# A change to a kernel

A Trainium2 kernel in raw Bass. Each change is traced through the code before it is run; then its result is given, and at the end why.

## The inputs

From the reference program:

~~~python
D_MODEL = 1024
BATCH = 1
SEQ = 512
DEPTH = 2
CHUNK = 64
LEFT_CHUNKS = 8
BAND_CHUNKS = LEFT_CHUNKS + 1
BAND_LEN = BAND_CHUNKS * CHUNK
HEAD_DIM = 64
MIX_A_WIDTH = D_MODEL // 2
MIX_B_WIDTH = D_MODEL - MIX_A_WIDTH
A_HEADS = MIX_A_WIDTH // HEAD_DIM
MAX_REL = 2 * CHUNK
SSM_GROUP = 16
SSM_GROUPS = MIX_B_WIDTH // SSM_GROUP
SSM_STATE = 64
DT_MIN = 1e-3
DT_MAX = 1e-1
C_WIDTH = D_MODEL
C_HEADS = C_WIDTH // HEAD_DIM
SB_BLOCK = 128
D_FF = -(-8 * D_MODEL // (3 * 256)) * 256
DEEPNORM_ALPHA = (2 * DEPTH) ** 0.25
DEEPNORM_BETA = (8 * DEPTH) ** -0.25
LN_EPS = 1e-5
N_EVEN = (DEPTH + 1) // 2
N_ODD = DEPTH // 2
EVEN_IN = 3 * MIX_A_WIDTH + MIX_B_WIDTH
ODD_IN = 3 * C_WIDTH
kernel_name = "hybrid_chunkattn_s5_stickbreak_deepnorm"
~~~

The reference program's inputs, by name, type and shape:

~~~text
x: float32 [1, 512, 1024]
even_w_in: float32 [1, 1024, 2048]
even_rel_bias: float32 [1, 8, 257]
ssm_lambda_re: float32 [1, 32, 64]
ssm_lambda_im: float32 [1, 32, 64]
ssm_b_re: float32 [1, 32, 64, 16]
ssm_b_im: float32 [1, 32, 64, 16]
ssm_c_re: float32 [1, 32, 16, 64]
ssm_c_im: float32 [1, 32, 16, 64]
ssm_d: float32 [1, 32, 16]
ssm_log_dt: float32 [1, 32]
ssm_glu_w: float32 [1, 512, 512]
ssm_glu_b: float32 [1, 512]
even_w_out: float32 [1, 1024, 1024]
odd_w_in: float32 [1, 1024, 3072]
odd_w_out: float32 [1, 1024, 1024]
ffn_w1: float32 [2, 1024, 2816]
ffn_w3: float32 [2, 1024, 2816]
ffn_w2: float32 [2, 2816, 1024]
ln_mix_g: float32 [2, 1024]
ln_mix_b: float32 [2, 1024]
ln_ffn_g: float32 [2, 1024]
ln_ffn_b: float32 [2, 1024]
~~~

## The kernel

This version passes the check below. Parts that the changes do not touch are left out, as marked.

~~~python
import math
from contextlib import ExitStack
import numpy as np
import concourse.bass as bass
from concourse import mybir
P = 128
D = 1024
S = 512
KT = D // P
NT = S // P
DFF = 2816
FT = DFF // P
WA = 512
AT = WA // P
# ... lines 15 to 20 left out
G, GI, PS = 32, 16, 64
PAIRS = G // 2
GQ = G // AT
PQ = PAIRS // AT
L = P // GI
NC = S // L
# ... lines 27 to 30 left out
WB = 1024
RAW = 3
WS = 5
# ... lines 34 to 39 left out
JOINED = 6
# ... lines 41 to 63 left out
def build(nc, x, even_w_in, rel, lam_re, lam_im, b_re, b_im, c_re, c_im, d_skip, log_dt, glu_w, glu_b,
          even_w_out, odd_w_in, odd_w_out, w1, w3, w2, ln_mix_g, ln_mix_b, ln_ffn_g, ln_ffn_b, out):
    loads, load_of, users = [], [], []
# ... lines 67 to 72 left out
    def tiles_of(w, r0, c0, cols, n):
        return w[r0:r0 + n * P, c0:c0 + cols].rearrange("(k p) n -> p k n", p=P)
    def row_tiles(w, r0, c0, cols):
        block_of(tiles_of(w, r0, c0, cols, WB // cols))
    ewi, ewo = even_w_in[0], even_w_out[0]
    owi, owo = odd_w_in[0], odd_w_out[0]
# ... lines 79 to 97 left out
    P1, P4, P2, P5, P6, P7, P3 = range(7)
    HALF0, HALF1, FULL = "half 0", "half 1", "full"
    BATCHES = JOINED // 2
    G_ORDER = [16, 17] + list(range(2 * JOINED, FREE_TILES)) + list(range(18, FT))
    G_PLAIN = len(G_ORDER)
# ... lines 103 to 110 left out
    UNITS = [[unit_of(name) for name in order.split()] + [(FULL, (j,)) for j in range(G_PLAIN - tail, G_PLAIN)]
             for order, tail in zip(OUT_ORDER, TAILS)]
    JOINT = [[unit for unit in row if unit[0] not in (HALF0, HALF1, FULL)] for row in UNITS]
    GS = 7 * BATCHES
    SUMS = ("3t", "1t", "2t", "4t"), ("1s", "3s", "N", "L")
    def ffn_blocks(layer):
# ... lines 117 to 125 left out
        for kind, part in UNITS[layer]:
# ... lines 127 to 136 left out
            elif kind in (P2, P4):
                if part not in lower_left:
                    lower_left[part] = len(loads)
                    loads.append(tiles_of(w2[layer], (JOINED + 2 * part) * P, 0, S, 2))
                    users.append([])
                users[lower_left[part]].append(len(load_of))
                load_of.append(lower_left[part])
            else:
# ... lines 145 to 152 stand in the diff
        feature_tile(owi, D + m * P)
    OOUT = len(load_of)
    for k in range(KT):
        row_tiles(owo, k * P, 0, D)
    ffn_blocks(1)
    NBLK = len(load_of)
    def passed(b):
        return sum(b >= f + 2 * FT for f in FFN)
    def paired(b):
        return any(f + PLAIN_BLOCKS <= b < f + 2 * FT for f in FFN)
    def ordinary(n):
        return n - 2 * SEVENS * passed(n)
    def slot(b):
        return (b + (PRODUCT_SLOTS - 2 * SEVENS) * passed(b)) % WS
    def raw_slot(b):
# ... lines 168 to 173 stand in the diff
        return out_first(layer) + len(UNITS[layer])
    def out_block(layer, kind, b):
        return out_first(layer) + UNITS[layer].index((kind, b))
    def joint_upto(layer, kind, b):
        return layer * GS + JOINT[layer].index((kind, b)) + 1
# ... lines 179 to 220 left out
    with ctx:
        base = 16512
        fence = ctx.enter_context(nc.sbuf_tensor("fence", [P, (229344 - base) // 4], F32))
        at = [base]
        def put(name, shape, dt=F32, off=None):
            o = at[0] if off is None else off
            t = nc.alloc_sbuf_tensor_at(name, shape, dt, offset=o)
            size = (4 * int(np.prod(shape[1:])) + 31) // 32 * 32
            if off is None:
                at[0] += size
            return t, o + size
        def fixed(name, shape, dt=F32):
            return put(name, shape, dt)[0]
        raw = fixed("raw", [P, RAW, WB])
        whi = fixed("whi", [P, WS, WB], F32R)
        wlo = fixed("wlo", [P, WS, WB], F32R)
        x_region = at[0]
        xhi = fixed("xhi", [P, KT, S], F32R)
        xlo = fixed("xlo", [P, KT, S], F32R)
        arena = at[0]
        t1, o = put("t1", [P, JOINED, S], F32, x_region)
        t2a, _ = put("t2a", [P, 2, S], F32, o)
        t3, o = put("t3", [P, JOINED, S], F32, x_region + 4 * S * KT)
        t2b, _ = put("t2b", [P, 2, S], F32, o)
        h = fixed("h", [P, NT, D])
        g_region = at[0]
# ... lines 247 to 249 left out
        g_full, _ = put("g_full", [P, FT, S], F32, g_region + 4 * FT * S)
# ... lines 251 to 254 left out
        t_full, _ = put("t_full", [P, 4, KT // 2, 2 * P], F32, o)
# ... lines 256 to 263 left out
        sg = fixed("sg", [P, 2, S])
# ... lines 265 to 316 left out
        y8, _ = put("y8", [P, L, GQ // 2 * GI], F32, e[0])
        uP = even("uP", [P, L, NC])
        kept, _ = put("kept", [P, S], F32, e[0])
# ... lines 320 to 338 left out
        assert o <= win_at + 4 * 4 * PQ * P
        ohi, o = put("ohi", [P, KT // 2, S], F32R, g_region)
        olo, o = put("olo", [P, KT // 2, S], F32R, o)
        oqk_hi, o = put("oqk_hi", [P, 2, 2, S], F32R, o)
        oqk_lo, o = put("oqk_lo", [P, 2, 2, S], F32R, o)
        ov, o = put("ov", [P, NT, D], F32, o)
        keep, o = put("keep", [P, 2, 2 * S], F32, o)
# ... lines 346 to 351 stand in the diff
        gk_dram = nc.dram_tensor("gk_scratch", (AT, P, P), F32, kind="Internal").ap()
        rel_dram = nc.dram_tensor("rel_scratch", (A_HEADS, 5 * P), F32, kind="Internal").ap()
        def sem(name):
            return ctx.enter_context(nc.semaphore(name))
        w_landed = [sem(f"w_landed{i}") for i in range(RAW)]
        w_hi, w_lo, w_used = sem("w_hi"), sem("w_lo"), sem("w_used")
        first_hi, first_lo = sem("first_hi"), sem("first_lo")
        x_landed = [sem(f"x_landed{i}") for i in range(NT)]
        lam_landed, b_landed, c_landed, rel_landed, glub_landed, d_landed = (
            sem(n) for n in ("lam_landed", "b_landed", "c_landed", "rel_landed", "glub_landed", "d_landed"))
        const_ready, const_zero = sem("const_ready"), sem("const_zero")
        turned, x_hi, x_ready = sem("turned"), sem("x_hi"), sem("x_ready")
        proj_out, v_out = sem("proj_out"), sem("v_out")
        dt_ready, m_ready, mag_ready, arg_ready, trig_ready, count_ready, ramp_ready, angle_done, angle_ready = (
            sem(n) for n in ("dt_ready", "m_ready", "mag_ready", "arg_ready", "trig_ready", "count_ready", "ramp_ready",
                             "angle_done", "angle_ready"))
        pl_ready, pl_turned, c_turned, par_out = (
            sem(n) for n in ("pl_ready", "pl_turned", "c_turned", "par_out"))
        u_stored, gk_stored, bd_ready = sem("u_stored"), sem("gk_stored"), sem("bd_ready")
        u_landed = [sem(f"u_landed{i}") for i in range(AT)]
        toep_landed = sem("toep_landed")
        wn_ready, cx_ready, gk_ready, xs_ready, decay_ready = (
            sem(n) for n in ("wn_ready", "cx_ready", "gk_ready", "xs_ready", "decay_ready"))
        ssm_done = sem("ssm_done")
        ssm_out = [sem(f"ssm_out{i}") for i in range(2)]
        tables_ready, pool_self = sem("tables_ready"), sem("pool_self")
        phases_ready = sem("phases_ready")
        relext_ready, rel_stored = sem("relext_ready"), sem("rel_stored")
        bias_landed = [sem(f"bias_landed{i}") for i in range(2)]
        s_done, s_biased, s_exp, p_ready, pt_done, pt_out, pv_done, ao_hi, ao_out = (
            sem(n) for n in ("s_done", "s_biased", "s_exp", "p_ready", "pt_done", "pt_out",
                             "pv_done", "ao_hi", "ao_out"))
        ao_kept = sem("ao_kept")
        y_gelu, y_hi, y_ready, glu_done, glu_sig, ob_ready, ob_hi, mix_b = (
            sem(n) for n in ("y_gelu", "y_hi", "y_ready", "glu_done", "glu_sig", "ob_ready", "ob_hi", "mix_b"))
        acc_half = sem("acc_half")
        acc_done, var_ready, std_ready, h_ready, h_last, lnp_landed, h_landed = (
            sem(n) for n in ("acc_done", "var_ready", "std_ready", "h_ready", "h_last", "lnp_landed", "h_landed"))
        silu_ready, g_ready, g_hi, g_lo = (sem(n) for n in ("silu_ready", "g_ready", "g_hi", "g_lo"))
        joint_hi, joint_lo, g_sum, t_sum, part_read = (
            sem(n) for n in ("joint_hi", "joint_lo", "g_sum", "t_sum", "part_read"))
        t_landed = [sem(f"t_landed{b}") for b in range(BATCHES)]
        x_sum, t_hi, t_lo = sem("x_sum"), sem("t_hi"), sem("t_lo")
# ... lines 395 to 401 stand in the diff
        omix_hi, omix = sem("omix_hi"), sem("omix")
        early_done, early_added = sem("early_done"), sem("early_added")
        dve_self, act_self = sem("dve_self"), sem("act_self")
        out_stored = sem("out_stored")
# ... lines 406 to 433 left out
        def run_ends(runs):
            return [m for m, _, end in runs if end == KT]
        EARLY_K = KT // 2
        MIX_AT = {6: 0, 9: 1, 12: 2, 15: 3, 20: 4, 21: 5, 23: 6}
        EARLY_AT = {20: (0, 1), 21: (2, 3), 22: (4, 5), 23: (6,), 24: (7,)}
        EARLY_BANK = (6, 7, 6, 7, 6, 6, 6, 7)
        def bank_added(i):
            return max([j + 1 for j in range(i) if EARLY_BANK[j] == EARLY_BANK[i]], default=0)
# ... lines 442 to 448 stand in the diff
            return [run for run in runs if run[0] < 2 * KT]
        def oqk_ends(n):
            return [m for m, _, end in oqk_runs(n) if end == KT]
        MAG_, AR_, AI_, F_, E_, _, TH8_, TURN8_ = range(8)
        def scratch(k):
            return ps[0:PAIRS, 6 + k // 4, k % 4 * P:(k % 4 + 1) * P]
        angles, turns = psf[:, 4 * S:4 * S + PAIRS * NC], psf[:, 0:PAIRS * NC]
# ... lines 456 to 467 left out
        def raw_of(b):
            if b < AT:
                return raw[:, raw_slot(b), :].rearrange("p (k g i) -> p k i g", k=KT, i=GI)
            return raw[:, raw_slot(b), :]
        def by_channel(w):
            return w.rearrange("p (k i g) -> p k i g", k=KT, i=GI)
# ... lines 474 to 485 left out
        def kept_of(i, part, parts=1):
# ... lines 487 to 500 left out
        def g_part(kind, b):
            if kind == P5:
                return gt[:, b % 2, :].rearrange("p (k n) -> p k n", k=2)
            k0 = 2 * b + (JOINED if kind in (P2, P4) else 0)
            return g_full[:, k0:k0 + 2, 2 * P * (kind in (P7, P4)):2 * P * (kind in (P7, P4)) + 2 * P]
        def joint_part(t, layer, kind, b):
            e = 2 * JOINT[layer].index((kind, b)) % (2 * JOINED)
# ... lines 508 to 513 stand in the diff
            eng = nc.sync
            issued = [0]
            def weights_upto(n):
                while issued[0] < len(loads) and users[issued[0]][0] < n:
                    r = issued[0]
                    b = users[r][0]
                    last = users[r - RAW][-1] if r >= RAW else -1
                    if last >= 0 and not paired(last):
                        sp_.wait_ge(w_lo, ordinary(last + 1))
                        for layer in range(2):
                            if out_first(layer) <= last < out_end(layer):
                                kind, part = UNITS[layer][last - out_first(layer)]
                                if kind == P1:
                                    sp_.wait_ge(t_sum, max(t_sum_upto(layer, f"{n}t{part}") for n in (1, 2)))
                                if kind in (P2, P4):
                                    sp_.wait_ge(t_sum, t_sum_upto(layer, f"4t{part}"))
                    if last >= 0 and paired(last):
                        layer = passed(last)
# ... lines 532 to 537 stand in the diff
                    issued[0] += 1
                    for layer in range(2):
                        if out_first(layer) <= b < out_end(layer):
# ... lines 541 to 546 stand in the diff
                    eng.dma_start(store[:, 2 * b:2 * b + 2, :], tiles_of(w2[layer], k0 * P, S, S, 2)).then_inc(t_landed[b], 16)
            xt = x[0].rearrange("(t p) d -> t p d", p=P)
            eng.dma_start(pl[:, 7, :], lam_re[0].rearrange("(a b) p -> a (b p)", b=2)).then_inc(lam_landed, 16)
            eng.dma_start(pl[:, 8, :], lam_im[0].rearrange("(a b) p -> a (b p)", b=2)).then_inc(lam_landed, 16)
# ... lines 551 to 573 left out
            def store_u(q):
                sp_.wait_ge(proj_out, q + 1)
# ... lines 576 to 661 left out
        def _(pool):
# ... lines 663 to 678 left out
            def first_lower(half):
                if half:
                    pool.wait_ge(w_hi, 1)
# ... lines 682 to 684 left out
                eng.tensor_tensor(by_channel(wlo[:, 0, :])[:, cols], raw_of(0)[:, cols],
                                  by_channel(whi[:, 0, :].bitcast(F32))[:, cols], ALU.subtract).then_inc(
                                      w_lo if half else first_lo, 1)
            def lower_upto(n):
                while split[0] < min(n, NBLK):
                    b = split[0]
                    pool.wait_ge(w_hi, ordinary(b + 1))
# ... lines 692 to 698 stand in the diff
                own[0] += 1
                ins.then_inc(pool_self, 1)
                pool.wait_ge(pool_self, own[0])
            def sum_of_products(o_, a, b, c, d, op, signal, value):
                n = int(np.prod(o_.shape[1:]))
                t0, t1 = (gt[:, k, 0:n].rearrange("p (a b c) -> p a b c", b=o_.shape[2], c=GI) for k in range(2))
# ... lines 705 to 707 left out
                eng.tensor_tensor(o_, t0, t1, op).then_inc(signal, 1)
# ... lines 709 to 718 left out
            def build_out(q, half):
# ... lines 720 to 722 left out
                lo = half * (L // 2)
# ... lines 724 to 756 left out
            def norm(n, f):
                lower_upto(f + 2)
            def plain_lowers(layer):
# ... lines 760 to 767 left out
                split[0] = out_end(layer)
            norm(0, FFN[0])
            plain_lowers(0)
            pool.wait_ge(g_ready, FT)
            pool.wait_ge(joint_lo, max(joint_upto(0, P5, b) for b in range(BATCHES)))
            pool.wait_ge(g_sum, max(g_sum_upto(0, f"N{b}") for b in range(BATCHES)))
            eng.memset(newest, 1.0).then_inc(const_zero, 1)
# ... lines 775 to 782 stand in the diff
                    lower_upto(min(OQK + m + WS + 1, OOUT + WS))
            lower_upto(OOUT + WS)
            norm(2, FFN[1])
            plain_lowers(1)
            norm(3, NBLK)
        @block.scalar
        def _(act):
# ... lines 790 to 792 left out
            def slot_free(b):
                if b >= WS and paired(b - WS):
                    layer = passed(b) - 1
                    act.wait_ge(half_used, layer * PRODUCTS + min(
                        PRODUCTS, 2 * (PRODUCT_SLOTS + b - FFN[layer] - 2 * FT + 1) - HALVES))
                elif b >= WS:
                    act.wait_ge(w_used, ordinary(b - WS + 1))
# ... lines 800 to 809 stand in the diff
                ins.then_inc(act_self, 1)
                act.wait_ge(act_self, own[0])
            def first_upper(half):
                if half == 0:
                    act.wait_ge(w_landed[0], 16)
                cols = slice(half * KT // 2, (half + 1) * KT // 2)
                eng.copy(by_channel(whi[:, 0, :])[:, cols], raw_of(0)[:, cols]).then_inc(w_hi if half else first_hi, 1)
            def upper_x(n, t):
                act.wait_ge(turned, NT * n + t + 1)
                c = turned_at(n, t)
                eng.copy(xhi[:, :, t * P:(t + 1) * P],
                         psf[:, c:c + D].rearrange("p (k n) -> p k n", k=KT)).then_inc(x_hi, 1)
# ... lines 822 to 837 left out
            def project_out(n, dst, scale=None):
                act.wait_ge(w_used, ordinary((n if n < AT else n + 4) + 1))
# ... lines 840 to 891 left out
            def qk_out(n):
# ... lines 893 to 977 left out
            def glu_gate(m):
                if m % 2:
                    act.wait_ge(w_used, ordinary(GLU + m // 2 + 1))
# ... lines 981 to 997 left out
            glu_upper(2)
            glu_upper(3)
            def norm(n, f):
# ... lines 1001 to 1017 stand in the diff
                def t_upper(j):
                    act.wait_ge(x_sum, 4 * layer + (0, 2, 1, 3)[j] + 1)
                    eng.copy(thi[:, j], t_full[:, j]).then_inc(t_hi, 1)
                def plain_gate(m):
                    c = layer * FT + m
                    act.wait_ge(w_used, ordinary(f + (2 * m if m < PLAIN else m + PLAIN) + 1))
                    if m >= 2:
                        act.wait_ge(g_ready, c - 1)
                    eng.activation(sg[:, m % 2, :], ps[:, 2 * (m % 2), :], ACT.Silu).then_inc(silu_ready, 1)
                def half_upper(s):
# ... lines 1028 to 1030 left out
                    if s < HALVES:
                        act.wait_ge(w_used, ordinary(last_plain + 1 - WS + s // 2 + 1))
                    else:
                        act.wait_ge(half_used, layer * PRODUCTS + s - HALVES + 1)
                    if p in SUM_ORDER:
                        act.wait_ge(w_sum, sums_upto(layer, i, {P5: P6, P6: P3}.get(p, p)))
                        src = ps[:, SUM_BANK[p], :] if p in SUM_BANK else own_sum(p)
                    else:
                        b_ = pair_block(layer, i, p == P4)
                        act.wait_ge(*landed(b_))
                        src = raw_part(b_, p != P1)
                    eng.copy(whi_half[:, half_slot(layer, s), :], src).then_inc(half_hi, 1)
                def keep_p1(i):
                    g = layer * SEVENS + i
                    act.wait_ge(half_used, products_upto(layer, i, P1))
# ... lines 1046 to 1059 left out
                def joint_upper(kind, b):
# ... lines 1061 to 1069 left out
                    hi = joint_part(gsh, layer, kind, b)
# ... lines 1071 to 1074 left out
                def out_upper(u):
                    kind, part = UNITS[layer][u]
                    b_ = out_first(layer) + u
# ... lines 1078 to 1132 left out
                rounded[0] = out_end(layer)
            for k in range(KT):
                upper_upto(EOUT + k)
            upper_upto(FFN[0])
            norm(0, FFN[0])
# ... lines 1138 to 1152 stand in the diff
                if n >= 2:
                    act.wait_ge(k_ready, segments_upto(n - 1))
                eng.activation(piece_cols(keep[:, n % 2], w), z_of(n), ACT.Sigmoid, scale=-1.0).then_inc(keep_ready, 1)
                act.wait_ge(keep_ready, n + 1)
# ... lines 1157 to 1164 left out
            def oqk_outs(n):
                act.wait_ge(w_used, ordinary(OQK + n + 1))
                if n >= 4 and n % 2 == 0:
                    act.wait_ge(z_done, 3 * (n // 2 - 1))
                hi = oqk_hi[:, n // 2 % 2, n % 2, :]
                if n % 2 == 0:
                    eng.mul(hi, ps[:, qk_bank(n), :], QSCALE).then_inc(qk_hi, 1)
                else:
                    eng.copy(hi, ps[:, qk_bank(n), :]).then_inc(qk_hi, 1)
            def pair_out(j):
# ... lines 1175 to 1177 left out
                eng.copy(sg[:, j % 2, :], ps[:, 7, :]).then_inc(o_out, 1)
            def mix_upper(j):
                act.wait_ge(o_out, j + 1)
                if j >= EARLY_K:
                    act.wait_ge(w_used, ordinary(OOUT))
# ... lines 1183 to 1208 left out
        def _(dve):
# ... lines 1210 to 1219 left out
            def tt(o_, a, b, op):
                return eng.tensor_tensor(o_, a, b, op)
# ... lines 1222 to 1228 left out
            def products4(a_r, a_i, b_r, b_i, n, shape, held=t4):
                v4 = [t[:, 0:n] if len(shape) == 1 else
# ... lines 1231 to 1236 left out
            def cmul(o_r, o_i, a_r, a_i, b_r, b_i, n, shape):
                v4 = products4(a_r, a_i, b_r, b_i, n, shape, table4)
# ... lines 1239 to 1373 left out
            def rotate(q, part):
# ... lines 1375 to 1398 left out
                if part == 2:
                    settle()
                    v4 = products4(zr[:], zi[:], fr_, fi_, PQ * NC, (PQ, NC))
# ... lines 1402 to 1490 left out
            def norm(n):
                dve.wait_ge(lnp_landed, 32 * (n + 1))
                def both(t):
                    return psf[:, 2 * t * S:2 * (t + 1) * S]
                def statistics(t):
                    def residual(o_, rows):
                        link(eng.scalar_tensor_tensor(out=o_, in0=rows, scalar=ALPHA if n == 0 else 1.0, in1=o_,
                                                      op0=ALU.mult, op1=ALU.add))
                    if t < NT - 1:
                        dve.wait_ge(acc_done, (NT - 1) * n + t + 1)
                        residual(both(t), h[:, t, :])
                    for c in range(2):
                        if t == NT - 1:
                            if c == 0:
                                dve.wait_ge(acc_half, n + 1)
                            else:
                                dve.wait_ge(w_used, ordinary((EOUT + KT, out_end(0), OOUT + KT, out_end(1))[n]))
                            residual(ps[:, 2 * t + c, :], h[:, t, c * S:(c + 1) * S])
                        count(eng.bn_stats(stats[:, t, c, :], ps[:, 2 * t + c, :]))
                    settle()
                    link(eng.bn_aggr(mv[:, t, :], stats[:, t].rearrange("p a b -> p (a b)")))
                    eng.tensor_scalar(lns[:, t, 0:1], mv[:, t, 1:2], EPS, None, ALU.add).then_inc(var_ready, 1)
                def centre(t):
                    link(eng.scalar_tensor_tensor(out=both(t), in0=both(t), scalar=mv[:, t, 0:1],
                                                  in1=lnp[:, 0, :], op0=ALU.subtract, op1=ALU.mult))
                    dve.wait_ge(std_ready, NT * n + t + 1)
                    link(eng.reciprocal(lns[:, t, 2:3], lns[:, t, 1:2]))
                    for c in range(2 if n == 3 and t == NT - 1 else 1):
                        cols = slice(c * S, (c + 1) * S) if n == 3 and t == NT - 1 else slice(0, D)
                        eng.scalar_tensor_tensor(out=h[:, t, cols], in0=both(t)[:, cols], scalar=lns[:, t, 2:3],
                                                 in1=lnp[:, 1, cols], op0=ALU.mult, op1=ALU.add).then_inc(
                                                     h_ready if t < NT - 1 else h_last, 1)
                for t in range(NT):
                    statistics(t)
                    if n < 3 and t == 2:
                        lower_x(n + 1, 1)
                    centre(t)
                    if n < 3 and t == 1:
                        lower_x(n + 1, 0)
                if n < 3:
                    lower_x(n + 1, 2)
                    lower_x(n + 1, 3)
            def ffn(layer):
# ... lines 1534 to 1624 left out
                def joint_lower(kind, b):
                    dve.wait_ge(joint_hi, joint_upto(layer, kind, b))
                    lo, hi = (joint_part(t, layer, kind, b) for t in (gsl, gsh))
# ... lines 1628 to 1639 left out
                def out_lower(u):
                    b_ = out_first(layer) + u
# ... lines 1642 to 1664 left out
                def t_sums(name, b):
                    upper = raw[:, raw_slot(out_block(layer, P1, b)), :].rearrange("p (k n) -> p k n", k=2)
# ... lines 1667 to 1677 left out
                    if name == "4t":
                        b_ = out_block(layer, P4, b)
# ... lines 1680 to 1732 left out
                dve.wait_ge(w_lo, ordinary(out_first(layer) + FIRST_UNITS))
                for u in range(FIRST_UNITS, len(UNITS[layer])):
# ... lines 1735 to 1737 left out
                    out_lower(u)
                    sums(SUMS_BEHIND[layer].get(u, ""))
            dve.wait_ge(h_landed, 16 * NT)
# ... lines 1741 to 1746 stand in the diff
                dve.wait_ge(keep_ready, n + 1)
                if n >= 2:
                    dve.wait_ge(wt_done, n - 1)
# ... lines 1750 to 1768 left out
            def qk_lower(n):
                dve.wait_ge(qk_hi, n + 1)
                hi = oqk_hi[:, n // 2 % 2, n % 2, :].bitcast(F32)
                lo = oqk_lo[:, n // 2 % 2, n % 2, :]
                eng.scalar_tensor_tensor(out=lo, in0=ps[:, qk_bank(n), :], scalar=QSCALE if n % 2 == 0 else 1.0, in1=hi,
                                         op0=ALU.mult, op1=ALU.subtract).then_inc(qk_out, 1)
            for n in range(LEAD):
                qk_lower(n)
            def mix_lower(j):
                dve.wait_ge(omix_hi, j + 1)
                hi, lo = (ohi, olo) if j < EARLY_K else (xhi, xlo)
                tt(lo[:, j, :], sg[:, j % 2, :], hi[:, j, :].bitcast(F32), ALU.subtract).then_inc(omix, 1)
            def early_add(i):
                t, half = EARLY[i]
                c = slice(half * S, (half + 1) * S)
                if i < len(EARLY) - 1:
                    dve.wait_ge(early_done, i + 1)
                else:
                    dve.wait_ge(w_used, ordinary(OOUT + EARLY_K))
# ... lines 1788 to 1794 stand in the diff
                if 0 <= n < PIECES:
                    stick_weights(n)
                for m in oqk_ends(n):
# ... lines 1798 to 1813 left out
        def _(pe):
# ... lines 1815 to 1819 left out
            def feature_major(b, o_, hi, lo, nk=KT, col=0, cols=P, ready=None):
                pe.wait_ge(w_lo, ordinary(b + 1))
# ... lines 1822 to 1829 left out
            def token_rows(b, k, r, width, hi, lo, t, bank, n_half, start, stop, half0=0):
                open_ = any(out_first(layer) <= b < out_end(layer) for layer in range(2))
                c = slice(t * P, (t + 1) * P)
                for half in range(half0, half0 + n_half):
                    w = slice(r * width + half * S, r * width + half * S + S)
                    o_ = ps[:, bank + half, :]
                    eng.matmul(o_, hi[:, k, c], whi[:, slot(b), w], start=start, stop=False, skip_group_check=open_)
                    eng.matmul(o_, hi[:, k, c], wlo[:, slot(b), w], start=False, stop=False, skip_group_check=open_)
                    mm = eng.matmul(o_, lo[:, k, c], whi[:, slot(b), w], start=False, stop=stop, skip_group_check=open_)
                return mm
            def three_wide(o_, x_hi_, x_lo_, w_hi_, w_lo_, start, stop):
                eng.matmul(o_, x_hi_, w_hi_, start=start, stop=False, skip_group_check=True)
                eng.matmul(o_, x_hi_, w_lo_, start=False, stop=False, skip_group_check=True)
                return eng.matmul(o_, x_lo_, w_hi_, start=False, stop=stop, skip_group_check=True)
# ... lines 1844 to 1938 left out
            def ssm_products(steps):
                for q, s in steps:
# ... lines 1941 to 1952 left out
                    if s == 2:
# ... lines 1954 to 1956 left out
                        for g in range(GQ):
                            a, b = g // 2, g % 2
                            rows = slice(b * PS, (b + 1) * PS)
                            for part, w in enumerate((winr, wini)):
                                o_ = bank[rows, part * PQ * NC + a * NC:part * PQ * NC + (a + 1) * NC]
# ... lines 1962 to 2125 left out
            def overlapped(n, parts):
                pe.wait_ge(x_ready, NT * n + 2)
                for i, part in enumerate(parts):
                    part(0)
                    if i in (1, 2):
                        turn_normed(n, i + 1)
                pe.wait_ge(x_ready, NT * (n + 1))
                for part in parts:
                    part(1)
            def ffn(layer):
# ... lines 2136 to 2154 left out
                def seventh(i, p):
# ... lines 2156 to 2168 left out
                    if p in (P2, P5):
                        row = p == P5
# ... lines 2171 to 2181 left out
                    o_ = (p1p6 if p in (P1, P6) else p2p3 if p in (P2, P3) else p5p7)(i)[:, half * 2 * P:(half + 1) * 2 * P]
# ... lines 2183 to 2203 left out
                def joint(u):
# ... lines 2205 to 2210 left out
                    hi, lo = (joint_part(t, layer, kind, part) for t in (gsh, gsl))
# ... lines 2212 to 2219 left out
                def plain_half(u):
# ... lines 2221 to 2224 left out
                    if half:
                        pe.wait_ge(part_read, max(read_upto(layer, p) for p in (P5, P7)))
                    for ts in ((2, 3), (0, 1)):
                        if u == 0 and ts == (0, 1):
                            pe.wait_ge(g_ready, (layer + 1) * FT)
# ... lines 2230 to 2236 left out
                    mm.then_inc(w_used, 1)
                def plain_full(u):
                    pe.wait_ge(w_lo, ordinary(first + u + 1))
                    ready(u)
                    pe.wait_ge(part_read, max(read_upto(layer, p) for p in (P5, P7)))
                    for t in range(NT):
                        mm = token_rows(first + u, G_ORDER[units[u][1][0]], 0, D, ghi, glo, t, 2 * t, 2, False, False)
                    mm.then_inc(w_used, 1)
                for u in range(len(units) - TAILS[layer]):
                    kind = units[u][0]
                    if kind in (HALF0, HALF1):
                        plain_half(u)
                    elif kind == FULL:
                        plain_full(u)
                    else:
                        joint(u)
# ... lines 2253 to 2275 stand in the diff
                    if n > 1:
# ... lines 2277 to 2284 stand in the diff
                for k in range(k0, k1):
                    mm = three(ps[:, qk_bank(n), :], wh[:, k], wl[:, k], xhi[:, k, :], xlo[:, k, :], k == 0,
                               k == KT - 1)
                if k1 == KT:
                    mm.then_inc(w_used, 1)
            def stick_scores(n):
                p = n // 3
                if n % 3 == 0:
                    pe.wait_ge(qk_out, 2 * p + 2)
# ... lines 2294 to 2327 left out
            def early_part(i):
                t, half = EARLY[i]
                if i == 0:
                    pe.wait_ge(omix, EARLY_K)
                    pe.wait_ge(qk_out, 2 * KT)
# ... lines 2333 to 2336 left out
                for k in range(EARLY_K):
                    b = OOUT + k
                    if i == 0:
                        pe.wait_ge(w_lo, ordinary(b + 1))
                    c, w = slice(t * P, (t + 1) * P), slice(half * S, (half + 1) * S)
                    eng.matmul(ps[:, EARLY_BANK[i], :], ohi[:, k, c], whi[:, slot(b), w], start=k == 0, stop=False)
                    eng.matmul(ps[:, EARLY_BANK[i], :], ohi[:, k, c], wlo[:, slot(b), w], start=False, stop=False)
                    mm = eng.matmul(ps[:, EARLY_BANK[i], :], olo[:, k, c], whi[:, slot(b), w], start=False,
                                    stop=k == EARLY_K - 1)
                    if i == len(EARLY) - 1 and k < EARLY_K - 1:
                        mm.then_inc(w_used, 1)
# ... lines 2348 to 2354 stand in the diff
                    m, _, end = runs.pop(0)
                    oqk(m, 0, SCORES_BEHIND)
                    runs = [(m, SCORES_BEHIND, end)]
# ... lines 2358 to 2374 left out
            def mix_wanted(k):
                pe.wait_ge(omix, k + 1)
                pe.wait_ge(w_lo, ordinary(OOUT + k + 1))
# ... lines 2378 to 2403 left out
def kernel(**inputs):
# ... lines 2405 to 2408 left out
    for name in _INS:
        a = np.ascontiguousarray(inputs[name])
        arrays[f"in_{name}"] = a
        args.append(nc.dram_tensor(f"in_{name}", a.shape, mybir.dt.from_np(a.dtype), kind="ExternalInput").ap())
# ... lines 2413 to 2416 left out
~~~

## The check

Each version is built for the chip and then run in the instruction-level simulator with its race detector on. The run must end, and the outputs must be finite and agree with the reference within bounds. A version can fail by a data race, a semaphore race, a deadlock, NaN or inf, wrong values, a read of memory that it has not written, or a refusal by the build. The simulator fills memory that was never written with NaN and refuses most reads of bytes that still belong to an earlier tile. The race detector takes semaphore waits and drains, with what follows from them, as order. Queue order serves between TensorE's matmuls and transposes, except in the row-tile case below; on another engine it does not order a compute instruction's write after an earlier compute instruction's read, whatever the distance. It also counts as data races, when nothing orders them, two engines on one PSUM bank and 32-partition quadrant, reads included; two matmuls from different row tiles of one tiling mode into one bank and quadrant; and two Pool instructions in which different Q7 cores both read or both write the same 16 partitions, the cores being counted from each operand's start partition. A wait on an engine's compute instruction covers its earlier compute instructions. Most reads of SBUF or PSUM bytes last written under another tensor's name are refused, padding included.

## Change 1, to the kernel above

~~~diff
--- before.py
+++ after.py
@@ -145,8 +145,15 @@
                 load_of.append(None)
     ffn_blocks(0)
     OV = len(load_of)
-    for k in range(KT):
-        row_tiles(owi, k * P, 2 * D, D)
+    V_UNITS = [(p, part) for p in (P1, P2, P4, P5, P7, P6, P3) for part in range(2)]
+    V_END = OV + len(V_UNITS)
+    V_SUMS = [(P7, 0), (P7, 1), (P5, 0), (P6, 0), (P5, 1), (P6, 1), (P4, 0), (P4, 1)]
+    for p, part in V_UNITS:
+        if p in (P1, P2, P3):
+            k0 = 2 * part + (0 if p == P1 else KT // 2)
+            row_tiles(owi, k0 * P, 2 * D + S * (p == P3), S)
+        else:
+            load_of.append(None)
     OQK = len(load_of)
     for m in range(KT):
         feature_tile(owi, m * P)
@@ -168,6 +175,14 @@
         return load_of[b] % RAW
     def landed(b):
         return w_landed[load_of[b] % RAW], 16 * (load_of[b] // RAW + 1)
+    def v_block(p, part):
+        return OV + V_UNITS.index((p, part))
+    def v_used(p, part=1):
+        return ordinary(v_block(p, part) + 1)
+    def summed(b):
+        return OV <= b < V_END and load_of[b] is None
+    def v_sum_upto(p, part):
+        return V_SUMS.index((p, part)) + 1
     def out_first(layer):
         return FFN[layer] + 2 * FT
     def out_end(layer):
@@ -346,6 +361,16 @@
         wq, o = put("wq", [P, 2, 2 * S], F32, o)
         wT, o = put("wT", [P, 2, NT, S], F32, o)
         assert o <= g_region + 2 * 4 * FT * S, o - g_region
+        s_hi, o = put("s_hi", [P, 3, KT // 2, 2 * P], F32R, g_region)
+        s_lo, o = put("s_lo", [P, 3, KT // 2, 2 * P], F32R, o)
+        xf, o = put("xf", [P, KT, 2 * P], F32, o)
+        assert o <= g_region + 4 * S * 16
+        v1, o = put("v1", [P, 2, 2, S], F32, g_region + 4 * S * 24)
+        v2, o = put("v2", [P, 2, 2, S], F32, o)
+        v3, o = put("v3", [P, 2, 2, S], F32, o)
+        v4, o = put("v4", [P, 2, 2, S], F32, o)
+        s_full, o = put("s_full", [P, 2, KT // 2, 2 * P], F32, o)
+        assert o <= g_region + 2 * 4 * FT * S
         ps = ctx.enter_context(nc.psum_tensor("ps", [P, 8, S], F32))
         psf = ps[:].rearrange("p b n -> p (b n)")
         u_dram = nc.dram_tensor("u_scratch", (AT, P, S), F32, kind="Internal").ap()
@@ -395,7 +420,10 @@
         w_sum, half_hi, plain_lo, sum_lo, half_used = (
             sem(n) for n in ("w_sum", "half_hi", "plain_lo", "sum_lo", "half_used"))
         p1_kept, base_ready, middle, row_full = (sem(n) for n in ("p1_kept", "base_ready", "middle", "row_full"))
-        ov_done, ov_out, qk_hi, qk_out = (sem(n) for n in ("ov_done", "ov_out", "qk_hi", "qk_out"))
+        ov_out, qk_hi, qk_out = (sem(n) for n in ("ov_out", "qk_hi", "qk_out"))
+        right_landed = [sem(f"right_landed{part}") for part in range(2)]
+        v_sum, xf_ready, s_sum, s_rounded, s_lowered, v_first, v_kept, v_added = (
+            sem(n) for n in ("v_sum", "xf_ready", "s_sum", "s_rounded", "s_lowered", "v_first", "v_kept", "v_added"))
         z_done, beta_ready, keep_ready, k_ready, w_ready, wt_done, wt_act, wt_dve, opv_done, o_out, newest_ready = (
             sem(n) for n in ("z_done", "beta_ready", "keep_ready", "k_ready", "w_ready", "wt_done", "wt_act",
                              "wt_dve", "opv_done", "o_out", "newest_ready"))
@@ -442,7 +470,11 @@
         EARLY = [(t, half) for t in range(NT) for half in range(2)]
         LEAD = 2
         SCORES_BEHIND = 3
-        OV_ORDER = (3, 0, 1, 2)
+        S_ORDER = (P5, P7, P6, P3)
+        V_BANK = {P1: 0, P2: 0, P4: 2, P5: 4, P7: 0, P6: 0, P3: 2}
+        V_FIRST = (P1, P7, P6)
+        V_ADDS = ([(P4, 0), (P4, 1), (P5, 0), (P5, 1), (P7, 0), (P7, 1)] + [(P6, t) for t in range(2) for _ in range(3)]
+                  + [(P3, 0), (P3, 1)])
         def oqk_runs(n):
             p, r = divmod(n + 1, 3)
             runs = (((2 * p + 2, 0, 5),), ((2 * p + 2, 5, 8), (2 * p + 3, 0, 3)), ((2 * p + 3, 3, 8),))[r]
@@ -508,6 +540,16 @@
             return t[:, e:e + 2, :]
         def out_banks(kind):
             return {P1: (5, 7), P6: (5, 7), P7: (5, 7), P5: (1, 3), P3: (1, 3), P4: (4, 6), P2: (0, 2)}[kind]
+        def s_part(t, p):
+            return t[:, S_ORDER.index(p) % 3]
+        def v_store(p, part):
+            return {P5: v1, P6: v2, P7: v3, P4: v4}[p][:, part]
+        def source_of(b):
+            if summed(b):
+                return v_store(*V_UNITS[b - OV]).rearrange("p k n -> p (k n)")
+            return raw_of(b)
+        def v_added_upto(p, t):
+            return max(i + 1 for i, add in enumerate(V_ADDS) if add == (p, t))
         block = ctx.enter_context(nc.Block())
         @block.sync
         def _(sp_):
@@ -532,6 +574,9 @@
                         i, row = divmod(last - FFN[layer] - PLAIN_BLOCKS, 2)
                         sp_.wait_ge(w_sum, sums_upto(layer, i, SUM_ORDER[-1]))
                         sp_.wait_ge(plain_lo, plain_lowers_upto(layer, i, P4 if row else P2))
+                    if OV <= last < V_END and V_UNITS[last - OV][0] != P3:
+                        p, part = V_UNITS[last - OV]
+                        sp_.wait_ge(v_sum, v_sum_upto(P5 if p == P1 else P4, part))
                     src = loads[r]
                     dst = raw[:, r % RAW, :].rearrange("p (k n) -> p k n", k=src.shape[1])
                     eng.dma_start(dst, src).then_inc(w_landed[r % RAW], 16)
@@ -541,6 +586,14 @@
                             kind, part = UNITS[layer][b - out_first(layer)]
                             if kind == P1:
                                 load_right(layer, part)
+                    if b == out_end(0) - 1:
+                        load_right_columns()
+            def load_right_columns():
+                sp_.wait_ge(joint_lo, GS)
+                for part in range(2):
+                    for k0, p in ((0, P5), (KT // 2, P6)):
+                        eng.dma_start(v_store(p, part), tiles_of(owi, (k0 + 2 * part) * P, 2 * D + S, S, 2)).then_inc(
+                            right_landed[part], 16)
             def load_right(layer, b):
                 sp_.wait_ge(half_used, products_upto(layer, SEVENS - 1, P1 if b < 2 else P3))
                 for k0, store in ((JOINED + 2 * b, t3), (2 * b, t1)):
@@ -692,7 +745,7 @@
                     hi, lo = whi[:, slot(b), :].bitcast(F32), wlo[:, slot(b), :]
                     if b < AT:
                         hi, lo = by_channel(hi), by_channel(lo)
-                    eng.tensor_tensor(lo, raw_of(b), hi, ALU.subtract).then_inc(w_lo, 1)
+                    eng.tensor_tensor(lo, source_of(b), hi, ALU.subtract).then_inc(w_lo, 1)
                     split[0] += 1
             own = [0]
             def link(ins):
@@ -775,8 +828,33 @@
             pool.wait_ge(const_zero, 3)
             eng.affine_select(out=newest, in_=newest, compare_op=ALU.is_equal, fill=0.0, base=S - P - 1,
                               pattern=[[-1, S]], channel_multiplier=1).then_inc(newest_ready, 1)
+            def v_sums(p, part):
+                upper, lower = (raw[:, raw_slot(v_block(q, part)), :].rearrange("p (k n) -> p k n", k=2) for q in (P1, P2))
+                t1_, t2_, t3_, t4_ = (v_store(q, part) for q in (P5, P6, P7, P4))
+                if p == P7:
+                    pool.wait_ge(right_landed[part], 32)
+                    pool.wait_ge(w_used, ordinary(out_first(0) + max(
+                        u for u, unit in enumerate(UNITS[0]) if unit[0] == HALF1) + 1))
+                    o_, a, b_ = t3_, t2_, t1_
+                if p == P5:
+                    pool.wait_ge(*landed(v_block(P1, part)))
+                    pool.wait_ge(v_sum, v_sum_upto(P7, part))
+                    o_, a, b_ = t1_, t1_, upper
+                if p == P6:
+                    pool.wait_ge(v_sum, v_sum_upto(P5, part))
+                    o_, a, b_ = t2_, t2_, t1_
+                if p == P4:
+                    pool.wait_ge(*landed(v_block(P2, part)))
+                    pool.wait_ge(v_sum, v_sum_upto(P6, part))
+                    o_, a, b_ = t4_, lower, t2_
+                eng.tensor_tensor(o_, a, b_, ALU.subtract).then_inc(v_sum, 1)
+            v_sums(P7, 0)
+            v_sums(P7, 1)
             pool.wait_ge(w_lo, ordinary(out_end(0)))
-            norm(1, OV)
+            lower_upto(OV + 1)
+            for p, part in V_SUMS[2:]:
+                v_sums(p, part)
+            lower_upto(V_END)
             lower_upto(OQK + LEAD + 4)
             for n in range(PIECES):
                 for m in oqk_ends(n):
@@ -800,10 +878,13 @@
             def upper_upto(n):
                 while rounded[0] <= min(n, NBLK - 1):
                     b = rounded[0]
-                    act.wait_ge(*landed(b))
+                    if summed(b):
+                        act.wait_ge(v_sum, v_sum_upto(*V_UNITS[b - OV]))
+                    else:
+                        act.wait_ge(*landed(b))
                     slot_free(b)
                     hi = whi[:, slot(b), :]
-                    eng.copy(by_channel(hi) if b < AT else hi, raw_of(b)).then_inc(w_hi, 1)
+                    eng.copy(by_channel(hi) if b < AT else hi, source_of(b)).then_inc(w_hi, 1)
                     rounded[0] += 1
             def link(ins):
                 own[0] += 1
@@ -1001,17 +1082,41 @@
                 def std(t):
                     act.wait_ge(var_ready, NT * n + t + 1)
                     eng.activation(lns[:, t, 1:2], lns[:, t, 0:1], ACT.Sqrt).then_inc(std_ready, 1)
+                def keep_x(t):
+                    eng.copy(xf[:, :, t * P:(t + 1) * P],
+                             psf[:, 2 * t * S:2 * t * S + D].rearrange("p (k n) -> p k n", k=KT)).then_inc(xf_ready, 1)
                 for t in range(NT - 1):
                     if n < 3 and t == 2:
                         upper_x(n + 1, 0)
+                        if n == 1:
+                            keep_x(0)
                         upper_x(n + 1, 1)
                     std(t)
                 upper_upto(f + 3)
+                if n == 1:
+                    keep_x(1)
+                    keep_first(0)
                 std(NT - 1)
-                if n < 3:
+                if n == 1:
+                    keep_first(1)
+                    upper_x(2, 2)
+                    upper_upto(f + 4)
+                    upper_x(2, 3)
+                elif n < 3:
                     upper_upto(f + 4)
                     upper_x(n + 1, 2)
                     upper_x(n + 1, 3)
+            def keep_first(t):
+                if t == 0:
+                    act.wait_ge(v_first, 1)
+                else:
+                    act.wait_ge(w_used, v_used(P1))
+                eng.copy(sg[:, t, :], ps[:, V_BANK[P1] + t, :]).then_inc(v_kept, 1)
+            def s_upper(p):
+                act.wait_ge(s_sum, S_ORDER.index(p) + 1)
+                if p == P3:
+                    act.wait_ge(w_used, v_used(P5))
+                eng.copy(s_part(s_hi, p), s_full[:, p == P7]).then_inc(s_rounded, 1)
             def ffn(layer):
                 f = FFN[layer]
                 last_plain = f + PLAIN_BLOCKS - 1
@@ -1138,15 +1243,17 @@
             ffn(0)
             upper_upto(OV)
             norm(1, OV)
-            for k in range(KT):
-                upper_upto(OV + k)
+            upper_upto(v_block(P5, 0))
+            s_upper(P5)
+            s_upper(P7)
+            upper_upto(v_block(P5, 1))
+            act.wait_ge(w_used, v_used(P2))
+            eng.copy(ov[:, 0:2, 0:S], ps[:, V_BANK[P2]:V_BANK[P2] + 2, :]).then_inc(ov_out, 1)
+            upper_upto(v_block(P6, 1))
+            s_upper(P6)
+            upper_upto(v_block(P3, 1))
+            s_upper(P3)
             upper_upto(OQK + 3)
-            for i, t in enumerate(OV_ORDER):
-                if i < NT - 1:
-                    act.wait_ge(ov_done, i + 1)
-                else:
-                    act.wait_ge(w_used, ordinary(OV + KT))
-                eng.copy(ov[:, t, :], psf[:, 2 * t * S:2 * (t + 1) * S]).then_inc(ov_out, 1)
             def stick_gates(n):
                 w = PIECE_W[n % 3]
                 act.wait_ge(z_done, n + 1)
@@ -1741,6 +1848,52 @@
             norm(0)
             ffn(0)
             norm(1)
+            def rows_late(k0):
+                return psf[:, 4 * S:8 * S].rearrange("p (t k n) -> p k t n", t=2, k=KT)[:, k0:k0 + KT // 2]
+            def s_of(i):
+                return s_full[:, i].rearrange("p k (t n) -> p k t n", t=2)
+            def first_rows(k0):
+                return xf[:, k0:k0 + KT // 2, :]
+            def s_lower(p):
+                dve.wait_ge(s_rounded, S_ORDER.index(p) + 1)
+                tt(s_part(s_lo, p), s_full[:, p == P7], s_part(s_hi, p).bitcast(F32), ALU.subtract).then_inc(s_lowered, 1)
+            def v_add(o_, a, p, t, op=ALU.add):
+                if p in V_FIRST and t == 0:
+                    dve.wait_ge(v_first, V_FIRST.index(p) + 1)
+                else:
+                    dve.wait_ge(w_used, v_used(p))
+                tt(o_, a, ps[:, V_BANK[p] + t, :], op).then_inc(v_added, 1)
+            def own_adds(p, t):
+                dve.wait_ge(v_added, v_added_upto(p, t))
+            def v_of(t, half):
+                return ov[:, t, half * S:(half + 1) * S]
+            tt(s_of(0), rows_late(0), rows_late(KT // 2), ALU.add).then_inc(s_sum, 1)
+            dve.wait_ge(xf_ready, 2)
+            tt(s_of(1), first_rows(0).rearrange("p k (t n) -> p k t n", t=2), rows_late(0), ALU.subtract).then_inc(s_sum, 1)
+            s_lower(P5)
+            s_lower(P7)
+            dve.wait_ge(v_kept, 2)
+            for t in range(2):
+                v_add(v_of(2 + t, 0), sg[:, t, :], P4, t)
+            dve.wait_ge(s_lowered, 1)
+            tt(s_full[:, 0], s_full[:, 0], first_rows(0), ALU.subtract).then_inc(s_sum, 1)
+            for t in range(2):
+                v_add(v_of(2 + t, 1), sg[:, t, :], P5, t)
+            s_lower(P6)
+            dve.wait_ge(s_lowered, 3)
+            tt(s_full[:, 0], first_rows(KT // 2), s_full[:, 0], ALU.subtract).then_inc(s_sum, 1)
+            for t in range(2):
+                own_adds(P5, t)
+                v_add(v_of(t, 1), v_of(2 + t, 1), P7, t, ALU.subtract)
+            s_lower(P3)
+            own_adds(P7, 1)
+            for t in range(2):
+                v_add(v_of(2 + t, 0), v_of(2 + t, 0), P6, t)
+                v_add(v_of(2 + t, 1), v_of(2 + t, 1), P6, t)
+                v_add(v_of(t, 1), v_of(t, 1), P6, t)
+            for t in range(2):
+                own_adds(P6, t)
+                v_add(v_of(t, 1), v_of(t, 1), P3, t)
             def stick_weights(n):
                 w = PIECE_W[n % 3]
                 gate, part = keep[:, n % 2], wq[:, n % 2]
@@ -1788,7 +1941,7 @@
                 eng.scalar_tensor_tensor(out=h[:, t, c], in0=h[:, t, c], scalar=ALPHA, in1=ps[:, EARLY_BANK[i], :],
                                          op0=ALU.mult, op1=ALU.add).then_inc(early_added, 1)
             dve.wait_ge(newest_ready, 1)
-            dve.wait_ge(w_used, ordinary(OV))
+            dve.wait_ge(w_used, ordinary(V_END))
             for b in range(2):
                 link(eng.memset(wq[:, b, 2 * S - 1:], 0.0))
             for n in range(-1, PIECES + 1):
@@ -2253,23 +2406,49 @@
                 place = {u: G_ORDER[units[u][1][0]] for u in range(len(units) - TAILS[layer], len(units))}
                 last_blocks(first, len(units), TAILS[layer], ghi, glo, 2 * layer + 1, ready, place)
             ffn(0)
-            def v_part(k):
+            def v_unit(p, part):
                 def run(half):
-                    if half == 0:
-                        pe.wait_ge(w_lo, ordinary(OV + k + 1))
-                    for t in (2 * half, 2 * half + 1):
-                        mm = token_rows(OV + k, k, 0, D, xhi, xlo, t, 2 * t, 2, k == 0, k == KT - 1)
                     if half:
-                        mm.then_inc(w_used, 1)
+                        return
+                    b = v_block(p, part)
+                    pe.wait_ge(w_lo, ordinary(b + 1))
+                    if p == P1:
+                        pe.wait_ge(xf_ready, 1)
+                    if p == P4:
+                        pe.wait_ge(xf_ready, 2)
+                    if p == P5:
+                        pe.wait_ge(s_sum, 2)
+                    if p == P7:
+                        pe.wait_ge(ov_out, 1)
+                    if p == P3:
+                        pe.wait_ge(v_added, v_added_upto(P4, 1))
+                    if p in S_ORDER:
+                        pe.wait_ge(s_lowered, S_ORDER.index(p) + 1)
+                    for t in range(2):
+                        if p == P2:
+                            pe.wait_ge(v_kept, t + 1)
+                        if p == P6:
+                            pe.wait_ge(v_added, v_added_upto(P7, t))
+                        for r in range(2):
+                            k = 2 * part + r
+                            if p in S_ORDER:
+                                c = slice(t * P, (t + 1) * P)
+                                hi, lo = (s_part(x_, p)[:, k, c] for x_ in (s_hi, s_lo))
+                            else:
+                                row = t + (2 if p == P4 else 0)
+                                c = slice(row * P, (row + 1) * P)
+                                hi, lo = (x_[:, k + (0 if p == P1 else KT // 2), c] for x_ in (xhi, xlo))
+                            w = slice(r * S, (r + 1) * S)
+                            mm = three_wide(ps[:, V_BANK[p] + t, :], hi, lo, whi[:, slot(b), w], wlo[:, slot(b), w],
+                                            k == 0 and p not in (P2, P6), k == KT // 2 - 1)
+                        if t:
+                            mm.then_inc(w_used, 1)
+                        elif part and p in V_FIRST:
+                            mm.then_inc(v_first, 1)
                 return run
-            overlapped(2, [v_part(k) for k in range(KT // 2)])
-            for k in range(KT // 2, KT - 1):
-                for half in range(2):
-                    v_part(k)(half)
-            pe.wait_ge(w_lo, ordinary(OV + KT))
-            for i, t in enumerate(OV_ORDER):
-                token_rows(OV + KT - 1, KT - 1, 0, D, xhi, xlo, t, 2 * t, 2, False, True).then_inc(
-                    w_used if i == NT - 1 else ov_done, 1)
+            overlapped(2, [v_unit(p, part) for p, part in V_UNITS[0:4]])
+            for p, part in V_UNITS[4:]:
+                v_unit(p, part)(0)
             def oqk(n, k0=0, k1=KT):
                 b = OQK + n
                 if k0 == 0:
@@ -2277,8 +2456,6 @@
                         pe.wait_ge(qk_out, n - 1)
                         if n % 2 == 0 and n >= 6:
                             pe.wait_ge(o_out, n // 2 - 2)
-                    else:
-                        pe.wait_ge(ov_out, 1)
                     pe.wait_ge(w_lo, ordinary(b + 1))
                 wh = whi[:, slot(b), :].rearrange("p (k n) -> p k n", k=KT)
                 wl = wlo[:, slot(b), :].rearrange("p (k n) -> p k n", k=KT)
@@ -2348,7 +2525,7 @@
                 mm.then_inc(w_used if i == len(EARLY) - 1 else early_done, 1)
             for n in range(LEAD):
                 oqk(n)
-            pe.wait_ge(ov_out, NT)
+            pe.wait_ge(v_added, len(V_ADDS))
             for n in range(-1, PIECES + 1):
                 runs = oqk_runs(n)
                 if n == -1:
~~~

### Trace

1. The hunks in order.
   - Block list: the V projection becomes 14 units (P1, P2, P4, P5, P7, P6, P3, two parts each). Six load weights; eight have `load_of` None.
   - Helpers `v_block`, `v_used`, `summed`, `v_sum_upto`.
   - SBUF: `s_hi`, `s_lo`, `xf`, `v1`..`v4`, `s_full` over `g_region`.
   - Semaphores: `ov_done` goes; `right_landed`, `v_sum`, `xf_ready`, `s_sum`, `s_rounded`, `s_lowered`, `v_first`, `v_kept`, `v_added` come.
   - Tables `V_BANK`, `V_ADDS`; helpers `source_of`, `v_store`.
   - Sync: a wait on raw reuse, and `load_right_columns`.
   - Pool: `source_of` and `v_sums`.
   - ScalarE: rounding from `v_sum`; `keep_x`, `keep_first`, `s_upper`, the `ov` copy.
   - VectorE: S sums, `v_add` chain.
   - TensorE: `v_unit`, the removed `ov_out` wait, the final `v_added` wait.

2. Algebra. Does the product scheme give V? Pool forms t3 = B22-B12, t1 = B12-B11, t2 = B22-t1, t4 = B21-t2. VectorE forms S1 = A21+A22, S3 = A11-A21, S2 = S1-A11, S4 = A12-S2. Banks 0/1 hold P1, then P1+P2 (`start` false for P2), then P7, then P7+P6. The lower right gets P1+P5+P7+P6; the lower left P1+P4+P7+P6, with P4's sign turned inside t4; the upper right P1+P5-P7+(P7+P6)+P3. All four are the Winograd forms, so the arithmetic agrees.

3. Space, in rows of S fp32 (2048 bytes). `s_hi` 0-6, `s_lo` 6-12, `xf` 12-16, `v1` 24-28, `v2` 28-32, `v3` 32-36, `v4` 36-40, `s_full` 40-44. The limit is 2*FT = 44, and both asserts hold. `ohi` 0-4, `olo` 4-8, `oqk_hi` 8-12, `oqk_lo` 12-16, `ov` 16-24: `ov` misses every new operand.

4. Loads and raw slots. The six loads run P1.0, P1.1, P2.0, P2.1, P3.0, P3.1 over three slots. P2.1 takes P1.0's slot: it waits for its lowering and `v_sum_upto(P5, 0)` = 3. Pool runs `lower_upto(OV + 1)` and then P5.0, without needing P2.1. P3.0 takes P1.1's slot, waiting for `v_sum` 5 and the lowering in `lower_upto(V_END)`. No cycle. `right_landed[part]` gets two increments of 16 and is met at 32, the full total.

5. Could TensorE deadlock inside `overlapped`? P2.0 needs `v_kept` 2. `keep_first(1)` follows `std(3)`, which needs `var_ready` of t = 3 from VectorE's `statistics(3)`. That does not need `turn_normed(2, 3)`, the turn behind P2.0. The queue advances.

6. Banks of the products. P5 writes bank 4 after `s_sum` 2, so the late rows have been read. P7 overwrites bank 0 after `ov_out` 1. P6 waits for P7's adds per t; P3 waits for P4's. P1 waits for `xf_ready` 1 and P4 for `xf_ready` 2. The removed `ov_out` wait had guarded token tile 3, banks 6 and 7; `qk_bank` is left out, but the readers of the late rows in banks 4 to 7 are behind `s_sum` 2.

7. Operand legality. `tt(s_of(0), rows_late(0), rows_late(KT // 2), ALU.add)` takes two tensor inputs, both views of `psf[:, 4 * S:8 * S]`. The Trainium skill's PSUM page says that a VectorE instruction may take at most one PSUM tensor input, and that the second is read as zeros with no error. On the chip S1 would be A21 alone. Whether the builder refuses this or the simulator models it is not shown. `s_of(1)` has one PSUM input. This is a fault by the hardware rule with uncertain visibility in the check.

8. `keep_x` against VectorE. ScalarE at n = 1, t = 2 issues `upper_x(2, 0)`, which increments `x_hi` for t = 0, then `keep_x(0)`, reading `psf[:, 0:D]`, banks 0 and 1, then `upper_x(2, 1)`. VectorE issues `lower_x(2, 0)` after `centre(1)`. Its body is left out; it has to subtract `xhi` from the turned rows, so it reads the same banks once `x_hi` covers t = 0. Is `keep_x(0)` ordered with that read?
   - `keep_x(0)` increments only `xf_ready`. Its printed waiters are TensorE at P1 and P4 and VectorE after `norm(1)`, at `dve.wait_ge(xf_ready, 2)`. None stands before `lower_x(2, 0)`.
   - Nothing printed before `keep_x(0)` makes ScalarE wait for `lower_x`.
   - A wait on `upper_x(2, 0)`'s increment covers earlier ScalarE work, not the `keep_x(0)` behind it.
   With the per-tile wait that `x_hi`'s counting suggests, the two reads are concurrent on all four quadrants of banks 0 and 1. The PSUM page lists a ScalarE read against a VectorE read as a collision, and the check counts reads.

9. `keep_x(1)` similarly. ScalarE runs `std(2)`, `upper_upto(f + 3)`, `keep_x(1)` over banks 2 and 3. VectorE runs `statistics(2)`, which raises `var_ready`, then `lower_x(2, 1)`, then `centre(2)`. `std(2)` waits only for `var_ready`, raised before `lower_x(2, 1)`. The rounding waits concern weight landings, sums and `w_used`, none naming `lower_x(2, 1)`. A second unordered pair. VectorE cannot be assumed to wait for `keep_x(1)`: `std_ready` is raised by `std(2)`, ahead of it, and comes after `lower_x(2, 1)` in any case.

10. Late rows, for contrast. `upper_x(2, 2)` and `upper_x(2, 3)` read banks 4 to 7 on ScalarE. VectorE's S1 read follows `lower_x(2, 3)`, which needs those roundings, and ScalarE issues no further read there. That pair is ordered, unlike steps 8 and 9.

11. VectorE reuse. `s_full[:, 0]` is rewritten after `s_lowered` 1 and 3; `own_adds` covers accumulations in `ov`; `s_part` 0 is rewritten for P3 after P5's use. These close.

12. Weighing. The nearest failure is the pair of `keep_x` reads beside VectorE's `lower_x` on banks 0 to 3, with only the wait in the unprinted `lower_x` able to alter it. The two-PSUM-input add is second; it would appear as a refusal or wrong values if enforced. The forecast is a PSUM bank race.

Verdict before the run: it fails with a data race (chance of passing: 30 in 100).

### Result

The version was refused by the build.

~~~text
AssertionError: tensor_tensor: in0 and in1 cannot both be in PSUM; an instruction reads at most one non-scalar input from PSUM (copy one to SBUF first)
  line 2591, in kernel: build(nc, *args, out)
  line 1315, in build: @block.vector
  line 1870, in _: tt(s_of(0), rows_late(0), rows_late(KT // 2), ALU.add).then_inc(s_sum, 1)
  line 1328, in tt: return eng.tensor_tensor(o_, a, b, op)
~~~

## Trying a fix

Step 7 found the refused add: line 1870 gives `tensor_tensor` `rows_late(0)` and `rows_late(KT // 2)`, both in PSUM. One must reach SBUF first; `s_full[:, 0]` already has room. Steps 8 and 9 leave `keep_x` unordered, so it gets an `x_ready` wait.

~~~diff
--- before.py
+++ after.py
@@ -1084,4 +1084,5 @@
                     eng.activation(lns[:, t, 1:2], lns[:, t, 0:1], ACT.Sqrt).then_inc(std_ready, 1)
                 def keep_x(t):
+                    act.wait_ge(x_ready, NT * (n + 1) + t + 1)
                     eng.copy(xf[:, :, t * P:(t + 1) * P],
                              psf[:, 2 * t * S:2 * t * S + D].rearrange("p (k n) -> p k n", k=KT)).then_inc(xf_ready, 1)
@@ -1868,5 +1869,6 @@
             def v_of(t, half):
                 return ov[:, t, half * S:(half + 1) * S]
-            tt(s_of(0), rows_late(0), rows_late(KT // 2), ALU.add).then_inc(s_sum, 1)
+            link(eng.tensor_copy(s_of(0), rows_late(0)))
+            tt(s_of(0), s_of(0), rows_late(KT // 2), ALU.add).then_inc(s_sum, 1)
             dve.wait_ge(xf_ready, 2)
             tt(s_of(1), first_rows(0).rearrange("p k (t n) -> p k t n", t=2), rows_late(0), ALU.subtract).then_inc(s_sum, 1)
~~~

The copy leaves one PSUM input per VectorE instruction, and `link` orders it before the in-place add. The `x_ready` wait, 9 or 10, likely covers `lower_x(2, t)`, whose rounding ScalarE has already issued, so no cycle appears. No space is added. The risk lies in left-out bodies and in the overlays on `g_region`, which the build refusal kept from being run. Passing is more likely than not. Chance of passing: 66 in 100.

The patched version passed the check.

The pass confirms that the build accepts the copy and in-place add, and that the patched version, not run on a chip, satisfies the check. The patch cures the fault and keeps the product scheme. It costs one more VectorE instruction. The `x_ready` wait rests on a guess about the left-out `lower_x` and was not tested alone. The sums could also be reordered: S2 = A22 - S3, then S1 = S2 + A11, with at most one PSUM input each.

## Why change 1 failed

The builder lets an instruction read at most one non-scalar input from PSUM, and the Trainium skill's PSUM page gives the same limit for VectorE. The assertion fires while the VectorE block is emitted, before any simulation. Before the change, ScalarE took V out of PSUM with `eng.copy`, one input each, and the printed VectorE operations paired a PSUM operand with one in SBUF, such as `h`, `hi` or `lnp`.

On a chip. The build refuses this version, so no program exists and nothing reaches a chip.

The trace in hindsight. Step 7 found the refused line and quoted the rule, then left open whether the builder enforces it, and step 12 ranked it second. A refusal precedes every run, and both operands are printed as views of one PSUM tensor; the fault needed no unseen line and no schedule. A race that depends on the body of `lower_x` should not have stood above it.

The two pairs of reads in steps 8 and 9 were never tested. The failing version did not reach the simulator, and the patched version carries the `x_ready` wait from the start, so its pass neither proves nor refutes a race without that wait.

The row counts of step 3, up to 44, and the Winograd forms of step 2 hold.

To carry over. When a change adds a VectorE two-tensor operation, trace both inputs to their allocation; two non-scalar inputs in PSUM, of one tensor or of two, are refused at build, and a build refusal outranks any race that needs a run to appear.
